# A change to a kernel

A Trainium2 kernel in Tile. Each change is traced through the code before it is run; then its result is given, and at the end why.

## The inputs

From the reference program:

~~~python
D_MODEL = 1024
BATCH = 1
SEQ = 512
DEPTH = 2
CHUNK = 64
Q_BLOCK = 128
EPS = 1e-6
ROPE_THETA = 10000.0
SB_HEAD_DIM = 64
SB_WIDTH = D_MODEL // 2
SB_HEADS = SB_WIDTH // SB_HEAD_DIM
DF_HEAD_DIM = 64
DF_WIDTH = D_MODEL - SB_WIDTH
DF_HEADS = DF_WIDTH // (2 * DF_HEAD_DIM)
MIX_WIDTH = SB_WIDTH + DF_WIDTH
PROJ_WIDTH = 3 * SB_WIDTH + 3 * DF_WIDTH
D_FF = 4 * D_MODEL
kernel_name = "hybrid_stickbreak_diffattn_sqrelu"
_drawn_inputs = setup_inputs
def setup_inputs(seed: int = 0) -> dict:
    key = jax.random.key(seed)
    ks = jax.random.split(key, 14)
    f32 = jnp.float32
    out_scale = (2.0 * DEPTH) ** -0.5
    x = jax.random.normal(ks[0], (BATCH, SEQ, D_MODEL), f32)
    w_in = jax.random.normal(ks[1], (DEPTH, D_MODEL, PROJ_WIDTH), f32) * D_MODEL ** -0.5
    w_o = jax.random.normal(ks[2], (DEPTH, MIX_WIDTH, D_MODEL), f32) * (MIX_WIDTH ** -0.5) * out_scale
    attn_norm = 1.0 + 0.02 * jax.random.normal(ks[3], (DEPTH, D_MODEL), f32)
    subln_norm = 1.0 + 0.02 * jax.random.normal(ks[4], (DEPTH, 2 * DF_HEAD_DIM), f32)
    lam_q1 = 0.1 * jax.random.normal(ks[5], (DEPTH, DF_HEAD_DIM), f32)
    lam_k1 = 0.1 * jax.random.normal(ks[6], (DEPTH, DF_HEAD_DIM), f32)
    lam_q2 = 0.1 * jax.random.normal(ks[7], (DEPTH, DF_HEAD_DIM), f32)
    lam_k2 = 0.1 * jax.random.normal(ks[8], (DEPTH, DF_HEAD_DIM), f32)
    mlp_norm = 1.0 + 0.02 * jax.random.normal(ks[9], (DEPTH, D_MODEL), f32)
    w_ff1 = jax.random.normal(ks[10], (DEPTH, D_MODEL, D_FF), f32) * D_MODEL ** -0.5
    w_ff2 = jax.random.normal(ks[11], (DEPTH, D_FF, D_MODEL), f32) * (D_FF ** -0.5) * out_scale
    final_norm = 1.0 + 0.02 * jax.random.normal(ks[12], (D_MODEL,), f32)
    return {"x": x, "w_in": w_in, "w_o": w_o, "attn_norm": attn_norm,
            "subln_norm": subln_norm, "lam_q1": lam_q1, "lam_k1": lam_k1,
            "lam_q2": lam_q2, "lam_k2": lam_k2, "mlp_norm": mlp_norm,
            "w_ff1": w_ff1, "w_ff2": w_ff2, "final_norm": final_norm}
def setup_inputs(seed=0):
    import zlib
    import numpy as np
    out = dict(_drawn_inputs(seed))
    spreads = {}
    factors = {'attn_norm': 4.3, 'subln_norm': 8.0, 'mlp_norm': 3.566, 'final_norm': 2.888}
    for name, (base, spread) in spreads.items():
        noise = np.random.default_rng([zlib.crc32(name.encode()), seed]).standard_normal(out[name].shape)
        drawn = base * np.exp(spread * noise) if base else spread * noise
        out[name] = __import__('jax').numpy.asarray(drawn.astype(out[name].dtype))
    for name, factor in factors.items():
        out[name] = (out[name] * factor).astype(out[name].dtype)
    return out
~~~

## The kernel

This version passes the check below. Parts that the changes do not touch are left out, as marked.

~~~python
import math
from contextlib import ExitStack
import concourse.bass as bass
import concourse.tile as tile
from concourse import mybir
from concourse.masks import make_identity
from concourse._compat import with_exitstack
F32 = mybir.dt.float32
F32R = mybir.dt.float32r
BF16 = mybir.dt.bfloat16
AF = mybir.ActivationFunctionType
ALU = mybir.AluOpType
AX = mybir.AxisListType
PSUM = bass.MemoryType.PSUM
P = 128
S = 512
D = 1024
L = 2
FF = 4096
KC = D // P
FC = FF // P
GROUPS = 4
GP = FC // GROUPS // 2
EPS = 1e-6
SCALE = 0.125
NEG = -1.0e30
MMC = 0.000422
ORDER = ("d0", "w0", "d1", "d2", "d3", "s0", "u0", "s1", "s2", "s3", "u2")
LAG2, LAG3, KSB = 2, 3, 8
MTB = 1
TB = 6
WARM = 8
RA, RB = (24, 26), (32, 31)
MAN = ()
APART = (("s", 0, 1), ("s", 3, 0), ("s", 3, 1))
_CTX = {}
DLY_R, DLY_D, DLY_S, DLY_Q = 3.5, 10.2, 9.0, 6.0
TAIL, ATT, DENSE, CAP = 6.0, 53.0, 145.0, 0.1
FORMS = ("11", "x3", "x2", "21", "x1", "x4", "22")
FORMS2 = ("11", "x3", "21", "x2", "x1", "x4", "22")
SIDE = {"11": 0, "x4": 1, "21": 2, "x1": 3, "x3": 4, "x2": 5, "22": 6}
HOME = {"11": 0, "x1": 0, "x3": 1, "x2": 1, "x4": 1, "22": 2, "21": 2}
CHAIN = {"11": "X", "x2": "X", "x1": "X", "22": "X", "x3": "V", "x4": "V", "21": "Y"}
SUMS = {"11": (1, 0), "x3": (0, 1), "x2": (0, 0), "21": (1, 0), "x1": (0, 1), "x4": (0, 0), "22": (1, 1)}
QUADS = ("11", "12", "22", "21")
SBQ, SBK, SBV, DFQ, DFK, DFV = (i * 512 for i in range(6))
def _unit_list():
    units = []
    def qk(l, cq, ck, b):
        units.append(("p", l, cq + b * P))
        units.append(("p", l, ck + b * P))
    for l in range(L):
        for item in ORDER:
            b = int(item[1])
            if item[0] == "d":
                units.append(("x", l, b, 0))
                units.append(("x", l, b, 1))
            elif item[0] == "s":
                qk(l, SBQ, SBK, b)
            elif item[0] == "w":
                units.extend(("w", l, part) for part in range(4))
            else:
                units.extend(("v", l, SBV + b * P, half) for half in range(2))
        for half in (1, 0):
            for j in range(4):
                units.append(("o", l, half, j))
        for g in range(GROUPS):
            if g == 0:
                units.extend(("1", l, f) for f in range(2 * GP))
            else:
                units.extend(("s", l, g, j, form) for j in range(2) for form in FORMS)
            for form in FORMS2:
                for c in range(GP // 2):
                    units.append(("f", l, g, form, c))
    return units
_UNITS = _unit_list()
_INDEX = {u: i for i, u in enumerate(_UNITS)}
_RING = [i for i, u in enumerate(_UNITS) if u[0] not in "fs"]
_SLOT = {u: n for n, u in enumerate(_RING)}
_QUAD = [(l, g, q, c) for l in range(L) for g in range(GROUPS) for c in range(GP // 2) for q in QUADS]
_FIRST = [(l, g, j, q) for l in range(L) for g in range(1, GROUPS) for j in range(2) for q in QUADS]
class _Weights:
    def __init__(self, nc, dram, rawp, splp):
        self.nc, self.dram, self.rawp = nc, dram, rawp
        self.loaded = self.split = self.used = self.turn = 0
        self.raw, self.tiles, self.home, self.then = {}, {}, {}, {}
        self.depth = 3
        self.limit = len(_RING) // L
        self.eager = False
        self.pools = [splp]
        self.owner = {}
        self.rest_of = {}
    def load(self, n):
        while self.loaded < min(n, self.limit):
            i = _RING[self.loaded]
            t = self.rawp.tile([P, 1024], F32, tag="raw", name=f"raw{i}")
            self.nc.sync.dma_start(t, self.dram[self.loaded])
            self.raw[i] = t
            self.loaded += 1
    def round(self, o, src):
        if self.eager:
            return self.nc.vector.tensor_copy(o, src)
        return self.nc.scalar.activation(o, src, AF.Copy)
    def split_part(self, i, a, b):
        nc = self.nc
        if i not in self.tiles and i in self.home:
            self.tiles[i] = self.home[i]
        if i not in self.tiles:
            k = self.spot(i)
            self.owner[k] = i
            self.turn = k + 1
            hi = self.pools[k // 2].tile([P, 1024], F32R, tag="whi", name=f"whi{i}")
            lo = self.pools[k // 2].tile([P, 1024], F32R, tag="wlo", name=f"wlo{i}")
            self.tiles[i] = (hi, lo)
        hi, lo = self.tiles[i]
        raw = self.first if (i, b) == (0, P) else self.raw[i]
        h = self.round(hi[:, a:b], raw[:, a:b])
        self.last = h, nc.vector.tensor_tensor(
            out=lo[:, a:b], in0=raw[:, a:b], in1=hi[:, a:b].bitcast(F32), op=ALU.subtract)
    def spot(self, i):
        n = 2 * len(self.pools) if _UNITS[i][0] in "1fs" else 2
        return self.turn % n if self.turn < n else 0
    def do_split(self, n, ahead=None):
        while self.split < min(n, len(_UNITS)):
            i = self.split
            kind = _UNITS[i][0]
            if ahead is not None and i > ahead and self.owner.get(self.spot(i), -1) >= ahead:
                break
            if kind not in "fs":
                self.load(_SLOT[i] + 1)
            self.split_part(i, 0, 1024)
            self.rest_of[i] = self.last[1]
            self.split += 1
            if kind not in "fs":
                self.load(_SLOT[i] + self.depth)
            for fn in self.then.pop(i, ()):
                fn()
    def next(self, kind, alone=False):
        i = self.used
        assert _UNITS[i][0] in kind
        self.used += 1
        if i > 0 and not alone:
            self.do_split(i + 2 * len(self.pools), i)
        return self.tiles.pop(i)
@with_exitstack
def trunk(ctx, tc, opened, xT, w, w2, w1, gfin, lamv, cos, sin, out):
    nc = tc.nc
    cp = ctx.enter_context(tc.tile_pool(name="cp", bufs=1))
    wraw = ctx.enter_context(tc.tile_pool(name="wraw", bufs=3))
    wspl = ctx.enter_context(tc.tile_pool(name="wspl", bufs=2))
    ps = ctx.enter_context(tc.tile_pool(name="ps", bufs=2, space=PSUM))
    dp = ctx.enter_context(tc.tile_pool(name="dp", bufs=1, space=bass.MemoryType.DRAM))
# ... lines 153 to 155 left out
    def bank(tag, name):
        if tag == "any":
            tag = ("mm", "s", "s", "mm", "s")[turn[0] % 5]
            turn[0] += 1
        ring[0] += tag == "s"
        return ps.tile([P, 512], F32, tag=tag, name=name, bufs=banks[tag])
    if MAN:
        ctx.enter_context(tc.manual_schedule(engines={getattr(mybir.EngineType, e) for e in MAN}))
    W = _Weights(nc, w, wraw, wspl)
    cp.tile([P, 32], F32, tag="lead", name="lead")
    begin = cp.tile([P, 192], F32, tag="begin", name="begin")
    g_all, W.first = begin[:, 0:64], begin[:, 64:192]
    x = cp.tile([P, KC, S], F32, tag="x", name="x")
    h_hi = cp.tile([P, KC, S], F32R, tag="h_hi", name="h_hi")
    h_lo = cp.tile([P, KC, S], F32R, tag="h_lo", name="h_lo")
    norms = cp.tile([P, 2, S], F32, tag="norms", name="norms")
    ssq, rbc = norms[:, 0, :], norms[:, 1, :]
    waves = cp.tile([P, 2, S], F32, tag="waves", name="waves")
    cos_t, sin_t = waves[:, 0, :], waves[:, 1, :]
    edge = cp.tile([P, S], F32, tag="edge", name="edge")
    ident = edge[:, 384:512]
    lam_sm = cp.tile([P, L, 2], F32, tag="lamsm", name="lam_sm")
    lam_ex = cp.tile([P, L, 2], F32, tag="lamex", name="lam_ex")
    raws = [wraw.tile([P, 1024], F32, tag="raw", name=f"raw{i}") for i in range(2)]
    nc.scalar.dma_start(begin, opened)
    nc.scalar.dma_start(raws[0][:, P : 4 * P], w[0][:, P : 4 * P])
    for c in range(KC):
        nc.sync.dma_start(x[:, c, :], xT[c])
        if c % 2 == 0:
            for i in range(c < 4, 2):
                nc.sync.dma_start(raws[i][:, c * P : (c + 2) * P], w[i][:, c * P : (c + 2) * P])
    W.raw = dict(enumerate(raws))
    W.loaded = 2
    W.load(3)
    make_identity(nc, ident)
    mhalf = cp.tile([P, 4], F32, tag="mhalf", name="mhalf")
    nc.vector.memset(mhalf, -0.5)
    nc.gpsimd.memset(edge[:, 0:384], 0.0)
    prime = cp.tile([P, 1], F32, tag="prime", name="prime")
    nc.scalar.activation(prime, mhalf[:, 0:1], AF.Exp)
    zeros = edge.bitcast(BF16)
    pw = bank("t", "warm")
    for _ in range(WARM):
        nc.tensor.matmul(pw, zeros[:, 0:128], zeros[:, 128:640], start=True, stop=True)
    def gcol(which, l, c):
        i = {"attn": l * 8, "mlp": 16 + l * 8, "final": 32, "sub": 40 + l}[which] + c
        return g_all[:, i : i + 1]
    nlam = cp.tile([P, L], F32, tag="nlam", name="nlam")
    gsub = cp.tile([P, L], F32, tag="gsub", name="gsub")
    rcol = cp.tile([P, 4], F32, tag="rcol", name="rcol")
    ms = cp.tile([P, 4], F32, tag="ms", name="ms")
    mean = cp.tile([P, 4], F32, tag="mean", name="mean")
    r2 = cp.tile([P, 4], F32, tag="r2", name="r2")
    fin = cp.tile([P, 24], F32, tag="fin", name="fin")
    cp.tile([P, 24], F32, tag="trail", name="trail")
    def split(hi, lo, src):
        a = nc.scalar.activation(hi, src, AF.Copy)
        nc.vector.tensor_tensor(out=lo, in0=src, in1=hi.bitcast(F32), op=ALU.subtract)
        return a
    def split_less(hi, lo, src):
        a = nc.scalar.activation(hi, src, AF.Copy, scale=-1.0)
        nc.vector.scalar_tensor_tensor(
            out=lo, in0=src, scalar=-1.0, in1=hi.bitcast(F32), op0=ALU.mult, op1=ALU.subtract)
        return a
    def make_h(c, g):
        a = nc.scalar.activation(h_hi[:, c, :], x[:, c, :], AF.Copy, scale=g)
        return a, nc.vector.scalar_tensor_tensor(
            out=h_lo[:, c, :], in0=x[:, c, :], scalar=g, in1=h_hi[:, c, :].bitcast(F32),
            op0=ALU.mult, op1=ALU.subtract)
    def add_sq(c, first, sqt, eng=nc.gpsimd):
        if first:
            return nc.scalar.activation(ssq, x[:, c, :], AF.Square), None
        sq = sqt("sq")
        s = nc.scalar.activation(sq, x[:, c, :], AF.Square)
        return s, eng.tensor_tensor(out=ssq, in0=ssq, in1=sq, op=ALU.add)
    def behind(a, b):
        tc.add_manual_dep(a.ins, b.ins.name, mybir.DependencyInfo(
            mybir.DependencyClass.NoSync, mybir.DependencyReason.DATA), reason="order")
    W.behind = behind
    def rms_a(src, inv_n, col, name, floor=None, last=None):
        pt = bank("t" if floor is None else "s", "rs_" + name)
        for j in range(4):
            turned = nc.tensor.transpose(pt[:, j * P : (j + 1) * P], src[:, j * P : (j + 1) * P], ident)
            if last is not None:
                behind(turned, last)
        nc.vector.tensor_reduce(out=ms, in_=pt.rearrange("p (j f) -> p j f", j=4), axis=AX.X, op=ALU.add)
        if floor is None:
            nc.vector.tensor_scalar(out=ms, in0=ms, scalar1=inv_n, scalar2=EPS, op0=ALU.mult, op1=ALU.add)
        else:
            nc.vector.scalar_tensor_tensor(
                out=ms, in0=ms, scalar=inv_n, in1=floor, op0=ALU.mult, op1=ALU.add)
        nc.gpsimd.tensor_tensor(out=col, in0=ms, in1=mhalf, op=ALU.pow)
    def rms_square(src, name):
        pt = bank("t", "rs_" + name)
        for j in range(4):
            nc.tensor.transpose(pt[:, j * P : (j + 1) * P], src[:, j * P : (j + 1) * P], ident)
        nc.vector.tensor_reduce(out=mean, in_=pt.rearrange("p (j f) -> p j f", j=4), axis=AX.X, op=ALU.add)
        nc.vector.tensor_scalar(out=mean, in0=mean, scalar1=1.0 / D, scalar2=EPS, op0=ALU.mult, op1=ALU.add)
        nc.vector.reciprocal(r2, mean)
    def rms_b(bc, name, col, tag="t"):
        pt = bank(tag, "rb_" + name)
        for j in range(4):
            nc.tensor.transpose(pt[:, j * P : (j + 1) * P], col[:, j : j + 1].to_broadcast([P, P]), ident)
        nc.scalar.copy(bc, pt)
    def three(pt, a, b, first, last, goes_on=False):
        ah, al = a
        bh, bl = b
        return (
            nc.tensor.matmul(pt, ah, bh, start=first, stop=False, skip_group_check=goes_on),
            nc.tensor.matmul(pt, ah, bl, start=False, stop=False, skip_group_check=goes_on),
            nc.tensor.matmul(pt, al, bh, start=False, stop=last, skip_group_check=goes_on))
    def hpair(c):
        return h_hi[:, c, :], h_lo[:, c, :]
    def wpair(u, c, n=P):
        return u[0][:, c * n : (c + 1) * n], u[1][:, c * n : (c + 1) * n]
    def block(name, tag="mm"):
        pt = bank(tag, name)
        u = W.next("px" if name[0] == "p" else "1")
        for c in range(KC):
            three(pt, wpair(u, c), hpair(c), c == 0, c == KC - 1)
            yield pt if c == KC - 1 else None
    def constants(a2):
        nc.sync.dma_start(cos_t, cos)
        nc.sync.dma_start(sin_t, sin)
        lam_in = a2.tile([P, L * 4 * 64], F32, tag="t", name="lam_in", bufs=TB)
        nc.sync.dma_start(lam_in, lamv.partition_broadcast(P))
        lam4 = lam_in.rearrange("p (l j d) -> p l j d", l=L, j=4)
        lam_pr = a2.tile([P, L, 2, 128], F32, tag="t", name="lam_pr", bufs=TB)[:, :, :, 0:64]
# ... lines 284 to 294 left out
    for l in range(L):
        with ExitStack() as actx:
            am = actx.enter_context(tc.tile_pool(name=f"am{l}", bufs=1))
            ap_ = actx.enter_context(tc.tile_pool(name=f"at{l}", bufs=1))
            a2 = actx.enter_context(tc.tile_pool(name=f"a2{l}", bufs=2))
            a3 = actx.enter_context(tc.tile_pool(name=f"a3{l}", bufs=2))
            md_hi = am.tile([P, 4, S], F32R, tag="mdh", name=f"mdh{l}")
            md_lo = ap_.tile([P, 4, S], F32R, tag="mdl", name=f"mdl{l}")
            vs = ap_.tile([P, 4, 8, P], F32R, tag="vs", name=f"vs{l}")
            vd_hi = ap_.tile([P, 4, 512], F32R, tag="vdh", name=f"vdh{l}")
            vd_lo = ap_.tile([P, 4, 512], F32R, tag="vdl", name=f"vdl{l}")
            ms_hi, ms_lo = vd_hi, vd_lo
            turned_ = ap_.tile([P, 2816], F32R, tag="turned", name=f"turned{l}")
# ... lines 308 to 311 left out
            def tt(name):
                return a2.tile([P, S], F32, tag="t", name=name, bufs=TB)
            def parts(name):
                return a2.tile([P, 2, 2, S], F32R, tag="hl", name=name)
# ... lines 316 to 368 left out
            def evict_v(pt, b, half):
                for n in range(2):
                    tb = 2 * half + n
                    src, r = pt[:, 256 * n : 256 * n + 256], rcol[:, tb : tb + 1]
                    hi, lo = (vs[:, tb, 2 * b : 2 * b + 4, a : a + 64] for a in (0, 64))
                    src = src.rearrange("p (h e) -> p h e", h=4)
                    nc.scalar.activation(hi, src, AF.Copy, scale=r)
                    nc.vector.scalar_tensor_tensor(
                        out=lo, in0=src, scalar=r, in1=hi.bitcast(F32), op0=ALU.mult, op1=ALU.subtract)
                if half == 1:
                    for i in (b, b + 1):
                        ready[("vs", i)] = clock[0] + 2.5
# ... lines 381 to 420 left out
            def defer(delay, fn):
                later.append((clock[0] + delay, fn))
                later.sort(key=lambda e: e[0])
            def stack_tiles(kind, b, which):
                nm = f"{l}{kind}{b}{which}"
                if which == "k":
                    pair = a2.tile([P, 2, 2, S], F32R, tag="stk", name="st" + nm)
                    out = [pair[:, 0], pair[:, 1], pair]
                else:
                    out = [a2.tile([P, 2, S], F32R, tag="stq", name="st" + nm)]
                stacks[(kind, b, which)] = out
                return out
            def move(dst, src):
                nc.sync.dma_start(dst.bitcast(F32), src.bitcast(F32))
# ... lines 435 to 443 left out
                def stack():
                    st = stack_tiles(kind, b, which)
                    for m in range(2):
                        r = slice(64 * m, 64 * m + 64)
                        if which == "q":
                            move(st[0][:, m, :], hl[r, :, :])
                        else:
                            for half in range(2):
                                move(st[half][:, m, :], hl[r, half, :].unsqueeze(1).to_broadcast([64, 2, S]))
# ... lines 453 to 483 left out
            def scores(pt, st, m, i):
                wp = P * (i + 1)
                q = st["q"][0]
                k, kl, pair = st["k"]
                qs = slice(i * P, (i + 1) * P)
                if i == 0:
                    both = pt[:, 0:256].rearrange("p (a k) -> p a k", a=2)
                    nc.tensor.matmul(both, q[:, m, qs], pair[:, :, m, 0:P], start=True, stop=True)
                    return
                nc.tensor.matmul(pt[:, 0:wp], q[:, m, qs], k[:, m, 0:wp], start=True, stop=False)
                nc.tensor.matmul(pt[:, 0:wp], q[:, m, qs], kl[:, m, 0:wp], start=False, stop=True)
            def s1_sb(u):
# ... lines 496 to 498 left out
                for i in (2 * half, 2 * half + 1):
# ... lines 500 to 503 left out
                    keep = a2.tile([P, S], F32, tag="ks", name="keep" + nm, bufs=KSB)
                    sig = a2.tile([P, S], F32, tag="ks", name="sig" + nm, bufs=KSB)
                    C = a3.tile([P, S + 1], F32, tag="C", name="C" + nm)
# ... lines 507 to 520 left out
            def s1_df(u):
# ... lines 522 to 524 left out
                if half == 0:
                    tops[b] = a3.tile([P, 4], F32, tag="top", name=f"top{l}{b}", bufs=3)
                top = tops[b]
                for i in (2 * half, 2 * half + 1):
                    wd = P * (i + 1)
                    nm = f"{l}d{b}{i}"
                    sm = a3.tile([P, 5], F32, tag="sm", name="sm" + nm, bufs=4)
# ... lines 532 to 534 left out
                    for m in range(2):
                        pt = bank("s", f"S{nm}{m}") if both is None else both[:, 256 * m : 256 * m + 256]
                        scores(pt, st, m, i)
                        p = a2.tile([P, S], F32, tag="ks", name=f"p{nm}{m}", bufs=KSB)
# ... lines 539 to 573 left out
            def table(fn, last):
                a = nc.scalar.activation(prime, mhalf[:, 0:1], fn)
                behind(a, last)
# ... lines 577 to 594 left out
            def s3(u, parts_):
# ... lines 596 to 626 left out
                if kind == "s":
                    if m == 0:
                        heads[("mt", b)] = a2.tile([P, S], F32, tag="mt", name=f"mt{l}{b}", bufs=MTB)
# ... lines 630 to 635 left out
                else:
                    os_ = a2.tile([P, S], F32, tag="mt", name=f"os{l}{b}", bufs=MTB)
# ... lines 638 to 640 left out
                    rc = a3.tile([P, 4], F32, tag="rc", name=f"rc{l}{b}")
# ... lines 642 to 653 left out
            def ok(key):
                return ready.get(key, 1e9) <= clock[0]
            late = []
            def start_norm():
                b, os_, sqo, rc = late[0]
                floor = a3.tile([P, 4], F32, tag="floor", name=f"floor{l}{b}")
                nc.vector.scalar_tensor_tensor(
                    out=floor, in0=tops[b], scalar=EPS, in1=tops[b], op0=ALU.mult, op1=ALU.mult)
                rms_a(sqo, 1.0 / P, rc, f"d{l}{b}", floor)
                return 0.43
            def finish():
                b, os_, _, rc = late.pop(0)
                rb = tt(f"rb{l}{b}")
                rms_b(rb, f"d{l}{b}", rc, "s")
                nc.gpsimd.tensor_mul(os_, os_, rb)
                split(md_hi[:, b, :], md_lo[:, b, :], os_)
                return 0.43
# ... lines 671 to 683 left out
            def values(u, parts_):
                while not ok(("v" + u["kind"], u["b"])):
                    yield 0
                yield from s3(u, parts_)
# ... lines 688 to 746 left out
                def walk(name, kind, b, which):
                    if kind in "wu":
                        for _ in all_values() if kind == "w" else values_of(b):
                            yield None
                    else:
                        yield from block(name, "mm")
# ... lines 753 to 790 left out
            clock[0] = 1e8
            for c in at:
                left += c
            print("attn", l, "dense", done, "spent", spent, "left", left)
# ... lines 795 to 798 left out
        with ExitStack() as fctx:
            fe = fctx.enter_context(tc.tile_pool(name=f"fe{l}", bufs=1))
            fp = fctx.enter_context(tc.tile_pool(name=f"ff{l}", bufs=1))
            f2 = fctx.enter_context(tc.tile_pool(name=f"f2{l}", bufs=2))
            last = l == L - 1
            y = {q: (fe if q == (0, 0) else fp).tile([P, 2, 512], F32, tag=f"y{q[0]}{q[1]}", name=f"y{q[0]}{q[1]}_{l}")
                 for q in ((0, 0), (1, 0), (0, 1), (1, 1))}
            def quad(g, q, c):
                return w2[((l * GROUPS + g) * GP // 2 + c) * len(QUADS) + QUADS.index(q)]
            kept = {(k, c): fp.tile([P, 1024], F32, tag=f"q{k}{c}", name=f"q{k}{c}_{l}")
                    for k in range(3) for c in range(GP // 2) if (k, c) != (2, 1)}
            kept[(2, 1)] = waves.rearrange("p a t -> p (a t)")
            sides = [[fp.tile([P, 7, 2, 256], F32R, tag=f"A{n}{j}", name=f"A{n}{j}_{l}") for n in "hl"] for j in range(2)]
            hx = [fp.tile([P, 3, 4, 256], F32R, tag=f"hx{n}", name=f"hx{n}_{l}") for n in "hl"]
            def fetch(g, form, c):
                t = W.raw[_INDEX[("f", l, g, form, c)]] = kept[(HOME[form], c)]
                nc.sync.dma_start(t, quad(g, "12" if form == "x3" else form, c))
                if form == "x3":
                    nc.gpsimd.dma_start(t, quad(g, "22", c), accum_op=ALU.add)
            def grow(g, form, q, c):
                t = W.raw[_INDEX[("f", l, g, form, c)]] = kept[(HOME[form], c)]
                if q == form:
                    nc.sync.dma_start(t, quad(g, q, c))
                else:
                    nc.gpsimd.dma_start(t, quad(g, q, c), accum_op=ALU.add)
            def on_chip(g, c):
                t = W.raw[_INDEX[("f", l, g, "x4", c)]] = kept[(1, c)]
                nc.vector.tensor_tensor(out=t, in0=t, in1=kept[(2, c)], op=ALU.add)
            def then(unit, fn, *args):
                W.then.setdefault(_INDEX[unit], []).append(lambda: fn(*args))
            groups = [(g, j) for g in range(1, GROUPS) for j in range(2)]
            spots = {"d": kept[(2, 1)], "e": norms.rearrange("p a t -> p (a t)")}
            serves = {"a": ("11", "x2"), "b": ("x1",), "c": ("22",), "d": ("21", "x4"), "e": ("x3",)}
            def bring(n, role):
                if n == len(groups):
                    return
                if role not in spots:
                    spots[role] = wraw.tile([P, 1024], F32, tag="raw", name=f"first_{role}{l}")
# ... lines 837 to 846 left out
            def add(to, by):
                nc.vector.tensor_tensor(out=spots[to], in0=spots[to], in1=spots[by], op=ALU.add)
            def skip():
                W.turn = (W.turn + 1) % 4
            def let_load():
                W.limit += len(_RING) // L if not last else 0
                W.load(W.loaded + W.depth)
# ... lines 854 to 888 left out
            if not last:
                park = dp.tile([KC, P, S], F32, tag="park", name="park")
                for c in range(KC):
                    nc.sync.dma_start(park[c], x[:, c, :])
            def tt2(out, a, b, op):
                return nc.vector.tensor_tensor(out=out, in0=a, in1=b, op=op)
            def evict_whole(pt, k):
                pair, which = k // 2, k % 2
                F = spots["de"[pair % 2]].rearrange("p (a t) -> p a t", a=4)
# ... lines 898 to 918 left out
            def scaled(out, c0, half, other, op):
                for c in range(4):
                    a = nc.vector.scalar_tensor_tensor(
                        out=out[:, c, :], in0=x[:, c0 + c, half], scalar=gcol("mlp", l, c0 + c), in1=other[:, c, :],
                        op0=ALU.mult, op1=op)
                    behind(a, ends["h"][1])
# ... lines 925 to 942 left out
            def temp(k, name):
                if k == 3:
                    return bank("o", name)
                while ring[0] % 3 != k:
                    bank("s", "skip")
                return bank("s", name)
            def chunk(j, k):
                return x[:, ((4, 5, 6, 7), (4, 5, 0, 1))[j][k], :]
            def quad_group(g, j, banks_):
                nm = f"{l}{g}{j}"
                X, V, Y = (temp(k, f"{n}{nm}") for k, n in zip(banks_, "XVY"))
                sx, v3 = x[:, 2, :], x[:, 3, :]
                F = [chunk(j, k) for k in range(4)]
                both = x[:, 4:8, :].rearrange("p (a b) t -> p a b t", b=2)[:, :, 0, :]
                if j:
                    both = x.rearrange("p (a b) t -> p a b t", b=4)[:, :, 0, :]
                hi, lo = ([e[:, k, :, :].rearrange("p a t -> p (a t)") for k in range(7)] for e in sides[j])
                for form in FORMS:
                    u = W.next("s")
                    to = {"x3": V, "x4": V, "21": Y}.get(form, X)
                    h = h_forms[form]
                    for pr in range(2):
                        for c in range(4):
                            at = 512 * pr + P * c
                            three(to[:, 256 * pr : 256 * pr + 256], (u[0][:, at : at + P], u[1][:, at : at + P]),
                                  (h[0][:, c, :], h[1][:, c, :]),
                                  form in ("11", "x3") and pr == c == 0, pr == 1 and c == 3, True)
                    if form == "11":
                        nc.scalar.copy(Y, X)
                    elif form == "x3":
                        nc.scalar.copy(v3, V)
                    elif form == "x2":
                        nc.scalar.copy(sx, X)
                    elif form == "21":
                        nc.scalar.activation(F[1], Y, AF.Relu)
                        nc.scalar.activation(F[1], F[1], AF.Square)
                        split(hi[0], lo[0], F[1])
                    elif form == "x1":
                        nc.vector.scalar_tensor_tensor(
                            out=F[2], in0=X, scalar=-1.0, in1=v3, op0=ALU.mult, op1=ALU.subtract)
                    elif form == "x4":
                        tt2(F[0], V, sx, ALU.add)
                        nc.scalar.activation(both, both, AF.Relu)
                        nc.scalar.activation(both, both, AF.Square)
                        split(hi[1], lo[1], F[2])
                        tt2(F[1], F[1], F[0], ALU.subtract)
                        tt2(F[0], F[2], F[0], ALU.subtract)
                        tt2(F[2], F[2], F[1], ALU.add)
                        split(sides[j][0][:, 3:5, :, :].rearrange("p k a t -> p (k a t)"),
                              sides[j][1][:, 3:5, :, :].rearrange("p k a t -> p (k a t)"),
                              x[:, 4:6, :].rearrange("p c t -> p (c t)"))
                    else:
                        nc.scalar.activation(F[3], X, AF.Relu, scale=-1.0)
                        nc.scalar.activation(F[3], F[3], AF.Square)
                    if j and form in ("11", "x3", "x2"):
                        rest_of_forms(0, {"11": "21", "x3": "x2", "x2": "22"}[form])
            def rest_of_forms(j, form):
                F = [chunk(j, k) for k in range(4)]
                hi, lo = ([e[:, k, :, :].rearrange("p a t -> p (a t)") for k in range(7)] for e in sides[j])
                if form == "21":
                    split(hi[2], lo[2], F[3])
                elif form == "x2":
                    split_less(hi[5], lo[5], F[2])
                elif form == "22":
                    tt2(F[3], F[2], F[3], ALU.subtract)
                    split(hi[6], lo[6], F[3])
            fresh = set() if last else set(y)
            def place(tb, j):
                return y[(tb // 2, j)][:, tb % 2, :]
            def gather(quad, banks_, rs=(0, 1)):
                steps = []
                for r in rs:
                    tb = 2 * quad[0] + r
                    o, by = place(tb, quad[1]), r2[:, tb : tb + 1]
                    if quad in fresh:
                        steps.append(nc.scalar.activation(o, banks_[r], AF.Copy, scale=by))
# ... lines 1019 to 1024 left out
            def forth(tb, j):
                pt = bank("t", f"xT{tb}{j}")
                for k in range(4):
                    nc.tensor.transpose(pt[:, k * P : (k + 1) * P], x[:, 4 * j + k, tb * P : (tb + 1) * P], ident)
                nc.scalar.activation(place(tb, j), pt, AF.Copy, scale=-1.0 if j else 1.0)
            columns, rests = {}, []
            def back(c):
                pt = bank("t", f"yT{l}{c}")
                for tb in range(4):
                    nc.tensor.transpose(pt[:, tb * P : (tb + 1) * P], place(tb, c // 4)[:, c % 4 * P : (c % 4 + 1) * P], ident)
                columns[c] = nc.vector.tensor_tensor(
                    out=x[:, c, :], in0=x[:, c, :], in1=pt, op=ALU.add if c < 4 else ALU.subtract)
                return make_h(c, gcol("attn", l + 1, c))
            def square(tb, j):
                return nc.scalar.activation(
                    ft(f"junk{tb}{j}"), place(tb, j), AF.Square, accum_out=fin[:, 4 * tb + 4 + j : 4 * tb + 5 + j])
            def add_half(bank_):
                o = place(3, 1)[:, 0:256]
                return nc.vector.scalar_tensor_tensor(
                    out=o, in0=bank_[:, 0:256], scalar=r2[:, 3:4], in1=o, op0=ALU.mult, op1=ALU.add)
            def last_row(bank_):
                half = [place(3, 1)[:, 0:256], bank_[:, 0:256]]
                m = [fin[:, n : n + 1] for n in (16, 17, 18, 19, 0)]
                by = r2[:, 3:4]
                ends = [nc.scalar.activation(
                    ft(f"junk3{n}")[:, 0:256], half[n], AF.Square, scale=by if n else 1.0,
                    accum_out=m[4] if n else m[1]) for n in range(2)]
                part = nc.vector.tensor_scalar(
                    out=m[2], in0=m[0], scalar1=m[1], scalar2=D * EPS, op0=ALU.add, op1=ALU.add)
                whole = nc.vector.tensor_tensor(out=m[4], in0=m[4], in1=m[2], op=ALU.add)
                nc.gpsimd.tensor_tensor(out=m[3], in0=m[4], in1=mhalf[:, 0:1], op=ALU.pow)
                return ends, part, whole
            def store_last(bank_):
                o = place(3, 1)
                done = store(3, 0, True)
                for n in range(2):
                    cols = slice(256 * n, 256 * n + 256)
                    nc.vector.scalar_tensor_tensor(
                        out=o[:, cols], in0=bank_[:, 0:256] if n else o[:, cols],
                        scalar=fin[:, 19:20], in1=x[:, 0, 0:256] if n else gf[1][:, cols], op0=ALU.mult, op1=ALU.mult)
                    nc.sync.dma_start(out[3, :, 512 + 256 * n : 768 + 256 * n], o[:, cols])
                return done
            def root(tb):
                m = [fin[:, 4 * tb + 4 + n : 4 * tb + 5 + n] for n in range(4)]
                s = nc.vector.tensor_scalar(
                    out=m[2], in0=m[0], scalar1=m[1], scalar2=D * EPS, op0=ALU.add, op1=ALU.add)
                nc.gpsimd.tensor_tensor(out=m[3], in0=m[2], in1=mhalf[:, 0:1], op=ALU.pow)
                return s
            def weigh(tb, j):
                o = place(tb, j)
                return nc.vector.tensor_mul(o, o, gf[j])
            def store(tb, j, weighed):
                o = place(tb, j)
                r = fin[:, 4 * tb + 7 : 4 * tb + 8]
                if weighed:
                    done = nc.scalar.activation(o, o, AF.Copy, scale=r)
                else:
                    done = nc.vector.scalar_tensor_tensor(
                        out=o, in0=o, scalar=r, in1=gf[j], op0=ALU.mult, op1=ALU.mult)
                (nc.scalar if (tb, j) == (3, 0) else nc.sync).dma_start(out[tb, :, 512 * j : 512 * j + 512], o)
                return done
            def in_order(*steps):
                for p, q in zip(steps[1:], steps):
                    behind(p, q)
            gf = [x[:, 2, :], x[:, 3, :]]
            def ft(name):
                n = turn[0] = turn[0] + 1
                return x[:, 4 + n % 4, :]
            for g in range(GROUPS):
# ... lines 1094 to 1117 left out
                for form in FORMS2:
# ... lines 1119 to 1125 left out
                    if tail and last:
                        turned = gather(total, to)
                        to = [temp(k, f"Z{l}{k}") for k in (r_, s_)]
                        opens = True
                        work = [(c, i, r, n) for r, n in ((0, 0), (1, 1), (1, 2)) for c in range(GP // 2) for i in range(2)]
                        halves = [to[1], bank("mm", "half")]
                        nc.tensor.matmul(
                            halves[1][:, 0:256], zeros[:, 0:128], zeros[:, 128:384], start=True, stop=False)
                        seed = nc.scalar.activation(
                            halves[1][:, 0:256], place(3, 1)[:, 256:512], AF.Copy, scale=mean[:, 3:4])
                    elif end and last and form == "x4":
                        work.sort(key=lambda e: e[2])
                    held = {}
                    for n, (c, i, r, part) in enumerate(work):
                        if c not in held:
                            held[c] = W.next("f")
                        u = held[c]
                        hi, lo = (e[:, :, i, :] for e in sides[c])
                        rs = slice(r * P, r * P + P)
                        mine = [m for m, e in enumerate(work) if e[2:] == (r, part)]
                        pt, b_ = to[r], wpair(u, i, 512)
                        if part:
                            pt = halves[part - 1][:, 0:256]
                            b_ = [e[:, 256 * part - 256 : 256 * part] for e in b_]
                        three(pt, (hi[:, SIDE[form], rs], lo[:, SIDE[form], rs]), b_,
                              opens and n == mine[0] and part < 2, n == mine[-1], not opens)
                        if tail and last and n == 3:
                            squares += [square(0, 0), seed, square(1, 0)]
                            first += [weighed[2], turned[1], came[1], root(0), weighed[3], root(1), store(0, 0, False)]
                            squares.append(store(0, 1, True))
                            first += [*gather(total, to, (0,)), store(1, 0, False)]
                            squares += [square(2, 1), store(1, 1, True)]
                        if end and not last and form == "22" and n % 2:
                            h = back(n // 2)
                            rests.append(h[1])
                            halfway = h
                    if tail:
                        break
                    if end or form not in ("x3", "21"):
                        came = gather(total, to)
                    if g and form in ("11", "x3"):
                        rest_of_forms(1, "x2" if form == "11" else "22")
                    if end and not last and form in ("21", "x2"):
                        for c in range(4 * (form == "x2"), 4 * (form == "x2") + 4):
                            nc.sync.dma_start(x[:, c, :], park[c])
                    if end and last and form == "x3":
                        for c in range(2):
                            nc.sync.dma_start(gf[c], gfin[512 * c : 512 * c + 512].partition_broadcast(P))
# ... lines 1174 to 1209 left out
        kind, l = u[0], u[1]
# ... lines 1211 to 1258 left out
def kernel(**inputs):
# ... lines 1260 to 1267 left out
    for name, a in laid.items():
        arrays[f"in_{name}"] = a
        args.append(nc.dram_tensor(f"in_{name}", a.shape, _mybir.dt.from_np(a.dtype), kind="ExternalInput").ap())
    args.append(nc.dram_tensor("out_xT", (4, P, D), F32, kind="ExternalOutput").ap())
# ... lines 1272 to 1276 left out
~~~

## The check

Each version is built for the chip and then run in the instruction-level simulator with its race detector on. The run must end, and the outputs must be finite and agree with the reference within bounds. A version can fail by a data race, a semaphore race, a deadlock, NaN or inf, wrong values, a read of memory that it has not written, or a refusal by the build. The simulator fills memory that was never written with NaN and refuses most reads of bytes that still belong to an earlier tile. Tile gives a tile its slot at its first write; tiles of one tag take their slots in the order in which the code first writes them, while other ready work may be reordered; a deadlock over slots is found when the kernel is built. The race detector takes semaphore waits and drains, with what follows from them, as order. Queue order serves between TensorE's matmuls and transposes, except in the row-tile case below; on another engine it does not order a compute instruction's write after an earlier compute instruction's read, whatever the distance. It also counts as data races, when nothing orders them, two engines on one PSUM bank and 32-partition quadrant, reads included; two matmuls from different row tiles of one tiling mode into one bank and quadrant; and two Pool instructions in which different Q7 cores both read or both write the same 16 partitions, the cores being counted from each operand's start partition. A wait on an engine's compute instruction covers its earlier compute instructions. Most reads of SBUF or PSUM bytes last written under another tensor's name are refused, padding included.

## Change 1, to the kernel above

~~~diff
--- before.py
+++ after.py
@@ -34,6 +34,13 @@
 MAN = ()
 APART = (("s", 0, 1), ("s", 3, 0), ("s", 3, 1))
 _CTX = {}
+ASIDE, PAD = 16, 64
+BACK, SWAP, HALF, FINE = "back", "swap", "half", "fine"
+FIRST_TURNS = [(BACK, a, b) for a in (0, 16, 32, 48) for b in (0, 16, 32, 48)]
+FIRST_TURNS += [(BACK, a, b) for a, b in (
+    (8, 8), (8, 24), (24, 8), (24, 24), (40, 40), (56, 56), (0, 8), (8, 16), (16, 8), (0, 24), (24, 16))]
+FIRST_TURNS += [(w, a, b) for w in (SWAP, HALF, FINE) for a, b in ((0, 0), (0, 16), (16, 16), (16, 32), (16, 0))]
+SECOND_TURNS = ((None, 0, 0), (None, 16, 16), (None, 0, 16), (BACK, 0, 0), (BACK, 16, 16), (HALF, 0, 0), (SWAP, 0, 0), (None, 32, 32))
 DLY_R, DLY_D, DLY_S, DLY_Q = 3.5, 10.2, 9.0, 6.0
 TAIL, ATT, DENSE, CAP = 6.0, 53.0, 145.0, 0.1
 FORMS = ("11", "x3", "x2", "21", "x1", "x4", "22")
@@ -74,6 +81,12 @@
                     units.append(("f", l, g, form, c))
     return units
 _UNITS = _unit_list()
+def _turn_of(u):
+    l, g = u[1], u[2]
+    if u[0] == "s":
+        n = ((l * 3 + g - 1) * 2 + u[3]) * 7 + FORMS.index(u[4])
+        return FIRST_TURNS[n // 2]
+    return SECOND_TURNS[l * GROUPS + g]
 _INDEX = {u: i for i, u in enumerate(_UNITS)}
 _RING = [i for i, u in enumerate(_UNITS) if u[0] not in "fs"]
 _SLOT = {u: n for n, u in enumerate(_RING)}
@@ -109,8 +122,11 @@
             k = self.spot(i)
             self.owner[k] = i
             self.turn = k + 1
-            hi = self.pools[k // 2].tile([P, 1024], F32R, tag="whi", name=f"whi{i}")
-            lo = self.pools[k // 2].tile([P, 1024], F32R, tag="wlo", name=f"wlo{i}")
+            kind = _UNITS[i][0]
+            a, b_ = _turn_of(_UNITS[i])[1:] if kind in "fs" else (0, ASIDE) if kind == "v" else (0, 0)
+            hi, lo = (
+                self.pools[k // 2].tile([P, 1024 + PAD], F32R, tag=f"w{n}", name=f"w{n}{i}")[:, at : at + 1024]
+                for n, at in (("hi", a), ("lo", b_)))
             self.tiles[i] = (hi, lo)
         hi, lo = self.tiles[i]
         raw = self.first if (i, b) == (0, P) else self.raw[i]
@@ -174,8 +190,9 @@
     cos_t, sin_t = waves[:, 0, :], waves[:, 1, :]
     edge = cp.tile([P, S], F32, tag="edge", name="edge")
     ident = edge[:, 384:512]
-    lam_sm = cp.tile([P, L, 2], F32, tag="lamsm", name="lam_sm")
-    lam_ex = cp.tile([P, L, 2], F32, tag="lamex", name="lam_ex")
+    small = cp.tile([P, 64], F32, tag="small", name="small")
+    lam_sm = small[:, 0:4].rearrange("p (l m) -> p l m", l=L)
+    lam_ex = small[:, 4:8].rearrange("p (l m) -> p l m", l=L)
     raws = [wraw.tile([P, 1024], F32, tag="raw", name=f"raw{i}") for i in range(2)]
     nc.scalar.dma_start(begin, opened)
     nc.scalar.dma_start(raws[0][:, P : 4 * P], w[0][:, P : 4 * P])
@@ -188,10 +205,10 @@
     W.loaded = 2
     W.load(3)
     make_identity(nc, ident)
-    mhalf = cp.tile([P, 4], F32, tag="mhalf", name="mhalf")
+    mhalf = small[:, 8:12]
     nc.vector.memset(mhalf, -0.5)
     nc.gpsimd.memset(edge[:, 0:384], 0.0)
-    prime = cp.tile([P, 1], F32, tag="prime", name="prime")
+    prime = small[:, 12:13]
     nc.scalar.activation(prime, mhalf[:, 0:1], AF.Exp)
     zeros = edge.bitcast(BF16)
     pw = bank("t", "warm")
@@ -200,14 +217,13 @@
     def gcol(which, l, c):
         i = {"attn": l * 8, "mlp": 16 + l * 8, "final": 32, "sub": 40 + l}[which] + c
         return g_all[:, i : i + 1]
-    nlam = cp.tile([P, L], F32, tag="nlam", name="nlam")
-    gsub = cp.tile([P, L], F32, tag="gsub", name="gsub")
-    rcol = cp.tile([P, 4], F32, tag="rcol", name="rcol")
-    ms = cp.tile([P, 4], F32, tag="ms", name="ms")
-    mean = cp.tile([P, 4], F32, tag="mean", name="mean")
-    r2 = cp.tile([P, 4], F32, tag="r2", name="r2")
-    fin = cp.tile([P, 24], F32, tag="fin", name="fin")
-    cp.tile([P, 24], F32, tag="trail", name="trail")
+    nlam = small[:, 16:18]
+    gsub = small[:, 20:22]
+    rcol = small[:, 24:28]
+    ms = small[:, 28:32]
+    mean = small[:, 32:36]
+    r2 = small[:, 36:40]
+    fin = small[:, 40:64]
     def split(hi, lo, src):
         a = nc.scalar.activation(hi, src, AF.Copy)
         nc.vector.tensor_tensor(out=lo, in0=src, in1=hi.bitcast(F32), op=ALU.subtract)
@@ -257,9 +273,20 @@
         for j in range(4):
             nc.tensor.transpose(pt[:, j * P : (j + 1) * P], col[:, j : j + 1].to_broadcast([P, P]), ident)
         nc.scalar.copy(bc, pt)
-    def three(pt, a, b, first, last, goes_on=False):
+    def walked(t, way):
+        n = t.shape[-1]
+        if way == BACK:
+            return t.rearrange("p (a b) -> p a b", b=32)[:, ::-1, :]
+        if way == SWAP:
+            return t.rearrange("p (a b c) -> p a b c", b=2, c=32)[:, :, ::-1, :]
+        if way == HALF:
+            return t.rearrange("p (a b c) -> p a b c", b=4, c=32)[:, :, ::-1, :]
+        return t.rearrange("p (a b c) -> p a b c", b=2, c=16)[:, :, ::-1, :]
+    def three(pt, a, b, first, last, goes_on=False, way=None):
         ah, al = a
         bh, bl = b
+        if way:
+            pt, bh, bl = (walked(e, way) for e in (pt, bh, bl))
         return (
             nc.tensor.matmul(pt, ah, bh, start=first, stop=False, skip_group_check=goes_on),
             nc.tensor.matmul(pt, ah, bl, start=False, stop=False, skip_group_check=goes_on),
@@ -808,7 +835,12 @@
             kept = {(k, c): fp.tile([P, 1024], F32, tag=f"q{k}{c}", name=f"q{k}{c}_{l}")
                     for k in range(3) for c in range(GP // 2) if (k, c) != (2, 1)}
             kept[(2, 1)] = waves.rearrange("p a t -> p (a t)")
-            sides = [[fp.tile([P, 7, 2, 256], F32R, tag=f"A{n}{j}", name=f"A{n}{j}_{l}") for n in "hl"] for j in range(2)]
+            sides = []
+            for j in range(2):
+                hi = fp.tile([P, 7, 2, 256], F32R, tag=f"Ah{j}", name=f"Ah{j}_{l}")
+                lo = fp.tile([P, 3648], F32R, tag=f"Al{j}", name=f"Al{j}_{l}")[:, 0 : 7 * 520]
+                lo = lo.rearrange("p (k b) -> p k b", k=7)[:, :, 0:512].rearrange("p k (a t) -> p k a t", a=2)
+                sides.append([hi, lo])
             hx = [fp.tile([P, 3, 4, 256], F32R, tag=f"hx{n}", name=f"hx{n}_{l}") for n in "hl"]
             def fetch(g, form, c):
                 t = W.raw[_INDEX[("f", l, g, form, c)]] = kept[(HOME[form], c)]
@@ -966,7 +998,8 @@
                             at = 512 * pr + P * c
                             three(to[:, 256 * pr : 256 * pr + 256], (u[0][:, at : at + P], u[1][:, at : at + P]),
                                   (h[0][:, c, :], h[1][:, c, :]),
-                                  form in ("11", "x3") and pr == c == 0, pr == 1 and c == 3, True)
+                                  form in ("11", "x3") and pr == c == 0, pr == 1 and c == 3, True,
+                                  _turn_of(("s", l, g, j, form))[0])
                     if form == "11":
                         nc.scalar.copy(Y, X)
                     elif form == "x3":
@@ -988,9 +1021,9 @@
                         tt2(F[1], F[1], F[0], ALU.subtract)
                         tt2(F[0], F[2], F[0], ALU.subtract)
                         tt2(F[2], F[2], F[1], ALU.add)
-                        split(sides[j][0][:, 3:5, :, :].rearrange("p k a t -> p (k a t)"),
-                              sides[j][1][:, 3:5, :, :].rearrange("p k a t -> p (k a t)"),
-                              x[:, 4:6, :].rearrange("p c t -> p (c t)"))
+                        split(sides[j][0][:, 3:5, :, :].rearrange("p k a t -> p k (a t)"),
+                              sides[j][1][:, 3:5, :, :].rearrange("p k a t -> p k (a t)"),
+                              x[:, 4:6, :])
                     else:
                         nc.scalar.activation(F[3], X, AF.Relu, scale=-1.0)
                         nc.scalar.activation(F[3], F[3], AF.Square)
@@ -1148,7 +1181,8 @@
                             pt = halves[part - 1][:, 0:256]
                             b_ = [e[:, 256 * part - 256 : 256 * part] for e in b_]
                         three(pt, (hi[:, SIDE[form], rs], lo[:, SIDE[form], rs]), b_,
-                              opens and n == mine[0] and part < 2, n == mine[-1], not opens)
+                              opens and n == mine[0] and part < 2, n == mine[-1], not opens,
+                              None if part else _turn_of(("f", l, g, form, c))[0])
                         if tail and last and n == 3:
                             squares += [square(0, 0), seed, square(1, 0)]
                             first += [weighed[2], turned[1], came[1], root(0), weighed[3], root(1), store(0, 0, False)]
~~~

### Trace

1. The hunks in order.
 - Constants `ASIDE, PAD`, the way names, and `FIRST_TURNS`/`SECOND_TURNS`: tables of (way, hi offset, lo offset).
 - `_turn_of`: indexes the tables by unit.
 - `split_part`: tiles of tags `whi`/`wlo` grow to 1088 columns and are used through a 1024-column window.
 - `small`: one [P, 64] tile replaces eleven little `cp` tiles; `trail` goes.
 - `walked` and `three(..., way)`: block-reordered views of the PSUM output and the moving operand.
 - `sides`: the low halves get a row pitch of 520 in a [P, 3648] tile.
 - `quad_group`: passes a way, and `split` takes 3-D operands.
 - The second product passes a way unless `part` is set.

2. Table lengths. `FIRST_TURNS` has 16 + 11 + 3·5 = 42 entries. For `("s", l, g, j, form)` the first n is ((0·3+0)·2+0)·7+0 = 0. For l=0, g=3, j=1, "22" it is (2·2+1)·7+6 = 41, giving entry 20. For l=1, g=3, j=1, "22" it is (5·2+1)·7+6 = 83, giving entry 41, the last. `SECOND_TURNS` has 8 entries and `l * GROUPS + g` ends at 7. Unit tuples match: `u[3]` is j and `u[4]` is form for "s". `_turn_of` is called in `split_part` only under `kind in "fs"`; others take (0, 16) or (0, 0). No index error.

3. Weight windows. The largest offset is 56: 56 + 1024 = 1080 ≤ 1088. The second table's largest is 32. Could a reader touch the unwritten margin? Readers take `u[0][:, at : at + P]` with at ≤ 512 + 384, and `wpair` with at most columns 512:1024 of the window; `split_part` writes 0:1024 of the same window through `hi[:, a:b]` and `lo[:, a:b]`. The generator unpacks in the order hi (a), lo (b_), and its name variable `n` gives tags "whi" and "wlo" as before. Comprehension scope leaves the parameters `a, b` alone, but `a, b_ = ...` does rebind `a`! `split_part(self, i, a, b)` next runs `self.round(hi[:, a:b], raw[:, a:b])`.

4. That rebinding by hand. A new tile enters the branch `if i not in self.tiles`. For unit 0, kind is "x" (ORDER begins with d0), so a becomes 0. A call made in pieces starts the new tile with its first piece, and `do_split` uses `self.split_part(i, 0, 1024)`. For kinds outside "fs" a is set to 0, which equals the passed a. For an "f" or "s" unit with a nonzero offset, a turns from 0 into the offset.

5. First such unit. l=0, g=0, "f": entry 0 is (None, 0, 0), so a stays 0. Then l=0, g=1, "s": n=0,1 give (BACK, 0, 0), a = 0. n=2 (j=0, "x2") gives `FIRST_TURNS[1]` = (BACK, 0, 16): a=0, only lo moves. n=8 (j=1, "x3") gives entry 4, (BACK, 16, 0): a = 16. Then `hi[:, 16:1024]` and `lo[:, 16:1024]` are written from `raw[:, 16:1024]`, and columns 0:16 of both windows are not written. Before that, the f units of l=0, g=1 come only after both j, so n=8 is met first.

6. Are those columns read? `quad_group` form "x3", j=1, pr=0, c=0: at = 0, stationary `u[0][:, 0:128]` and `u[1][:, 0:128]`. hi's window begins at tile column 16, so window columns 0:16 are tile columns 16:32; lo's offset is 0, so they are tile columns 0:16. Nothing in the printed code writes them for this unit: `self.rest_of[i] = self.last[1]` follows a single call with (0, 1024), and `then` hooks such as `rest_of_forms` write `sides`. Could `home` skip the branch? `if i not in self.tiles and i in self.home` would avoid the tile branch for a homed unit. The uses that fill `home` are not printed; the first-product units nevertheless reach the tile branch by the purpose of `_turn_of` for "s", and `spot` counts them in kinds "1fs". The bytes belong to an older tile of tag whi/wlo under another name (slots rotate through bufs=2), and a read of them is refused.

7. Does the older tile leave the bytes written? Earlier tiles in that slot with offset 0 wrote tile columns 0:1024. So the bytes hold `whi` data of an earlier unit, last written under another tensor's name. The simulator refuses that read rather than yielding a finite wrong sum. If the slot were fresh, the read would be of never-written memory, which is the same class.

8. Remaining places: walks. BACK on [P, 256] gives [P, 8, 32] with the blocks reversed; SWAP [P, 4, 2, 32], HALF [P, 2, 4, 32], FINE [P, 8, 2, 16]. Output and moving operand get the same permutation, so each column sum is unchanged. The start address stays in the same 2 KiB bank, and the Trainium skill's PSUM page states that `first_mm` clears the whole bank on the written quadrants, so the clear covers the same region. Whether the builder accepts a negative slice step is not shown; the skill does not say.

9. `sides` low. 7·520 = 3640 ≤ 3648; `[:, :, 0:512]` then a=2 gives [P, 7, 2, 256]. Each `e[:, k, :, :]` still flattens to 512 contiguous columns; `split` on 3:5 has shapes [P, 2, 512] on all sides, matching `x[:, 4:6, :]`. Columns 512:520 are unread. Uses in unprinted `evict_whole` are not judged.

10. `small`. Windows 0:4, 4:8, 8:12, 12:13, 16:18, 20:22, 24:28, 28:32, 32:36, 36:40, 40:64 are disjoint and inside 64. `memset(mhalf)` precedes the `prime` activation. The dtype is unchanged.

11. Space. `wspl` grows by 2·2·256 = 1024 B; a second FFN pool by as much; the low sides by 2·256 = 512 B; `small` saves about 256 B. Printed FFN tiles come to about 226944 B, attention to about 226848 B plus hidden tiles. The exact ceiling used by the builder is not shown; the printed sums stay under the 229376 B active size, so no refusal follows from them.

12. Weighing. The one certain fault is the reused name `a` in `split_part`: from unit n=8 of layer 0 on, any unit with a nonzero hi offset skips its first columns, and the matmul reads them. It does not depend on schedule. Negative steps and space are only possible refusals by the build. The forecast is a refused read of bytes that still belong to an earlier split tile.

Verdict before the run: it reads memory that it has not written, or goes out of bounds (chance of passing: 4 in 100).

### Result

The version read memory that it had not written, or went out of bounds.

~~~text
RuntimeError: Attempt to read data for sbuf tensor whi62_3535 (id: 442) accessed memory that's potentially conflicting with
  - whi58_3412 (line 128, id: 434)
~~~

## Trying a fix

Steps 3 to 7 found this fault: `whi62` is step 5's n=8 unit, layer 0, g=1, j=1, "x3". Tile columns 16:32 still carry `whi58`, the j=0 "x1" unit. The repair must keep `split_part`'s parameter `a`, so the offsets get other names.

~~~diff
--- before.py
+++ after.py
@@ -124,8 +124,8 @@
             self.turn = k + 1
             kind = _UNITS[i][0]
-            a, b_ = _turn_of(_UNITS[i])[1:] if kind in "fs" else (0, ASIDE) if kind == "v" else (0, 0)
+            at_hi, at_lo = _turn_of(_UNITS[i])[1:] if kind in "fs" else (0, ASIDE) if kind == "v" else (0, 0)
             hi, lo = (
                 self.pools[k // 2].tile([P, 1024 + PAD], F32R, tag=f"w{n}", name=f"w{n}{i}")[:, at : at + 1024]
-                for n, at in (("hi", a), ("lo", b_)))
+                for n, at in (("hi", at_hi), ("lo", at_lo)))
             self.tiles[i] = (hi, lo)
         hi, lo = self.tiles[i]
~~~

With `a` kept at 0, `do_split` fills window columns 0:1024 of both halves, which covers every printed read. Tile sizes, offsets and instruction counts stay the same, so no space is added. The build already took the reversed views, since the message comes from a running read. What remains is a fault after unit 62 that this one hid, such as a left-out use of the padded `sides` or a numerical slip in a walk; that looks unlikely. Chance of passing: 87 in 100.

The patched version passed the check.

The run confirms the renaming on the whole check; the patched version was not run on a chip. The patch cures the fault: `a` stays the first column to split, and every `hi` and `lo` offset of the change is kept. It adds no order and gives up nothing. The one run tested the change's other hunks together with the renaming, none of them alone.

## Why change 1 failed

The deciding rule, from the stated check and the message, is that most reads of bytes last written under another tensor's name are refused, this matmul's among them. Before the change no line of `split_part` assigned `a`, so the slices `a:b` kept the bounds that `do_split` passed, and the whole tile was written under its own name.

By the code a chip would be harmed too: the first 16 columns of both halves of this unit would hold earlier data, giving wrong sums without an error (not run).

The trace in hindsight. The forecast was right. Steps 3 to 6 decided it, and step 7 gave the older owner. One aside in step 6 does not fit the printed code: it lists `rest_of_forms` among the `then` hooks, while the printed lines call it directly in `quad_group` and in the second product's loop. It writes `sides` all the same, so the forecast does not rest on it.

Step 6 leaned on unprinted uses of `home`; the name `whi62` in the message settles that this unit took the tile branch. Reaching the simulator settles the doubts of steps 8 and 11: the build took the negative steps and the space. Step 11 set its sums against 229376 B, while the Trainium skill's page "SBUF — State Buffer" gives about 208 KiB usable; the build accepted the kernel all the same. Step 9 left the unprinted `evict_whole` unjudged; the patched version passed with it.

To carry over. When a change adds a local assignment inside a function, check whether it reuses a parameter's name, and follow the later uses of that parameter with the first table entry whose value differs from the one passed.
